# Output stores at the tail of the GpSimd DMA program of the tree-attention kernel, with group 9 cut into several DMAs

A Trainium2 kernel in Tile, reviewed for correctness before it was run.

## The reference

~~~python
import numpy as np
def setup_inputs():
    batch, heads, seq, dim = 8, 12, 512, 64
    depth = int(np.log2(seq))
    return {
        "Q": np.random.randn(batch, heads, seq, dim).astype(np.float32),
        "K": np.random.randn(batch, heads, seq, dim).astype(np.float32),
        "V": np.random.randn(batch, heads, seq, dim).astype(np.float32),
    }
def reference(Q: np.ndarray, K: np.ndarray, V: np.ndarray) -> np.ndarray:
    batch, heads, seq, dim = Q.shape
    scale = 1.0 / np.sqrt(dim)
    mask = np.zeros((seq, seq))
    for i in range(seq):
        mask[i, i] = 1
        parent = i
        while parent > 0:
            parent = (parent - 1) // 2
            mask[i, parent] = 1
    scores = np.einsum('bhqd,bhkd->bhqk', Q, K) * scale
    scores = scores + (1 - mask) * (-1e9)
    weights = np.exp(scores - np.max(scores, axis=-1, keepdims=True))
    weights = weights / (np.sum(weights, axis=-1, keepdims=True) + 1e-10)
    return np.einsum('bhqk,bhkd->bhqd', weights, V).astype(np.float32)
import numpy as _np_drawn
_drawn = setup_inputs
def setup_inputs():
    _np_drawn.random.seed(105976188)
    return _drawn()
~~~

## The kernel before

This version passed the check below.

~~~python
from contextlib import ExitStack
import numpy as np
import ml_dtypes
import concourse.bass as bass
import concourse.tile as tile
from concourse import bass_utils, mybir
from concourse._compat import with_exitstack
CODE = 2048.0
CODE_ROWS = 40
NOUT = 11
BEHIND = 56
UNITS = (
    ("A", 0), ("B", 0), ("L", 3), ("L", 1), ("A", 3), ("B", 3),
    ("T", 0), ("T", 3), ("T", 2), ("T", 1),
    ("A", 2), ("B", 2), ("L", 0), ("L", 2), ("A", 1), ("B", 1),
)
ROWS = {"T": 0, "L": 32, "A": 64, "B": 96}
WUNITS = (
    ("A", 3), ("B", 3), ("L", 1), ("L", 3), ("A", 0), ("B", 0),
    ("T", 1), ("T", 3), ("T", 0), ("T", 2),
    ("A", 2), ("B", 2), ("L", 0), ("L", 2), ("A", 1), ("B", 1),
)
MIXED = {1: 0, 3: 1, 0: 2, 2: 3}
LEAVES = {3: 0, 0: 1, 2: 2, 1: 3}
TOP = 6
TILE2 = (0, 12, 10, 2)
WTILE2 = (2, 12, 10, 0)
SELF = (2, 3, 2, 3)
ORDER = (2, 0, 3, 1)
PLACE = (1, 3, 0, 2)
VTILE = ((0, 0), (1, 0), (2, 0), (1, 1), (2, 1))
WVTILE = ((0, 0), (1, 0), (1, 1), (2, 0), (2, 1))
def _psum_unit(u):
    return 9 * (u % 2) + u // 2
def _slot_layout(t):
    found = sorted((_psum_unit(u), ROWS[kind]) for u, (kind, s) in enumerate(UNITS) if s == t)
    return [r for _, r in found], [u for u, _ in found]
def _rows(kind, parity):
    if parity and kind in "AB":
        return 64 + "AB".index(kind) + 2 * np.arange(32)
    return ROWS[kind] + np.arange(32)
def _nodes(u0, units=UNITS, parity=False):
    return np.concatenate([4 * _rows(kind, parity) + t for kind, t in units[u0:u0 + 4]])
def _path(n):
    return [1.0 if c == "1" else -1.0 for c in bin(n + 1)[3:]]
def _mask_codes():
    k1 = np.zeros((64, 128), np.float32)
    q1 = np.zeros((64, 4, 128), np.float32)
    k2 = np.zeros((64, 128), np.float32)
    q2 = np.zeros((64, 4, 128), np.float32)
    k1w = np.zeros((64, 128), np.float32)
    k2w = np.zeros((64, 128), np.float32)
    def key(codes, row, bits, col, node):
        path = _path(node)
        assert len(path) <= bits
        codes[row:row + len(path), col] = np.array(path) * CODE
        codes[row + bits, col] = -len(path) * CODE
    def query(codes, row, bits, col, node):
        path = _path(node)[:bits]
        codes[(slice(row, row + len(path)),) + col] = path
        codes[(row + bits,) + col] = 1.0
    for c, node in enumerate(_nodes(TOP)):
        key(k1, 0, 7, c, node)
    for c, node in enumerate(_nodes(TOP, WUNITS)):
        key(k1w, 0, 7, c, node)
    for t in range(4):
        for c, node in enumerate(_nodes(TILE2[t])):
            key(k2, 10 * t, 9, c, node)
        for c, node in enumerate(_nodes(WTILE2[t], WUNITS, True)):
            key(k2w, 10 * t, 9, c, node)
        for p in range(128):
            node = 4 * p + t
            query(q1, 0, 7, (PLACE[t], p), node)
            if p >= 32:
                query(q2, 10 * (SELF[t] if p < 64 else t), 9, (PLACE[t], p), node)
    return np.concatenate([k1, q1.reshape(64, -1), k2, q2.reshape(64, -1), k1w, k2w], axis=1)
EYE = ((0, 1, 2), (2, 3, 2), (6, -2, -1), (0, 3, 2), (1, 2, 1))
def _eye_twice():
    return np.concatenate([np.eye(128, dtype=np.float32)] * 2, axis=1)
@with_exitstack
def kernel_body(
    ctx: ExitStack,
    tc: tile.TileContext,
    Q: bass.AP,
    K: bass.AP,
    V: bass.AP,
    out: bass.AP,
):
    nc = tc.nc
    B, H, S, D = Q.shape
    P = nc.NUM_PARTITIONS
    assert S == 512 and D == 64 and P == 128 and (B * H) % 4 == 0
    scale = float(1.0 / np.sqrt(D))
    NH = B * H
    NQ = NH // 4
    NP = 2 * NQ
    WIDE = 8
    KB, VB, VO = 8, 16, 8
    assert NH % VB == 0
    fp32 = mybir.dt.float32
    bf16 = mybir.dt.bfloat16
    int32 = mybir.dt.int32
    AF = mybir.ActivationFunctionType
    ALU = mybir.AluOpType
    Qr = Q.rearrange("b h (p t) d -> p (b h) (t d)", t=4)
    Kr = K.rearrange("b h (p t) d -> p (b h) (t d)", t=4)
    Qw, Kw = [
        x.rearrange("b (h2 hp) (r s) d -> (hp r) (b h2) (s d)", hp=2, s=8) for x in (Q, K)
    ]
    Vr = V.rearrange("b h (p t) d -> p (b h) (t d)", t=4)
    Or = out.rearrange("b h (p t) d -> p (b h) (t d)", t=4)
    perm_dram = nc.inline_tensor(_eye_twice().astype(ml_dtypes.bfloat16), name="tree_eye")
    code_dram = nc.inline_tensor(
        _mask_codes()[0:CODE_ROWS].astype(ml_dtypes.bfloat16), name="tree_codes"
    )
    ctx.enter_context(tc.manual_schedule())
    consts = ctx.enter_context(tc.tile_pool(name="consts", bufs=1))
    loads = ctx.enter_context(tc.tile_pool(name="loads", bufs=4))
    vloads = ctx.enter_context(tc.tile_pool(name="vloads", bufs=3))
    work = ctx.enter_context(tc.tile_pool(name="work", bufs=4))
    etpool = ctx.enter_context(tc.tile_pool(name="etpool", bufs=3))
    small = ctx.enter_context(tc.tile_pool(name="small", bufs=4))
    opool = ctx.enter_context(tc.tile_pool(name="opool", bufs=NOUT))
    psS = ctx.enter_context(tc.tile_pool(name="psS", bufs=1, space=bass.MemoryType.PSUM))
    psT = ctx.enter_context(tc.tile_pool(name="psT", bufs=1, space=bass.MemoryType.PSUM))
    psO = ctx.enter_context(tc.tile_pool(name="psO", bufs=1, space=bass.MemoryType.PSUM))
    ptile = consts.tile([P, 256], bf16)
    codes = consts.tile([P, 1536], bf16)
    first = {}
    for name, src in (("K", Kr), ("Q", Qr)):
        first[name] = consts.tile([P, 2, 4, D], fp32, name=f"first{name}")
    def first_load(eng, name, src):
        eng.dma_start(
            out=first[name][:, :, :, :].rearrange("p h t d -> p h (t d)"), in_=src[:, 0:2, :]
        )
    first_load(nc.sync, "K", Kr)
    nc.scalar.dma_start(out=ptile[:, :], in_=perm_dram.ap())
    first_load(nc.scalar, "Q", Qr)
    nc.sync.dma_start(out=codes[0:CODE_ROWS, :], in_=code_dram.ap())
    eye = ptile[:, 0:256]
    def eye_blocks(first, x, y):
        return bass.AP(
            eye.tensor, eye.offset + 32 * first,
            [list(eye.ap[0]), [32 * x, 2], [32 * y, 2], [1, 32]],
        )
    qperm, *perms = [eye_blocks(*e) for e in EYE]
    k1code = codes[:, 0:128]
    q1code = codes[:, 128:640]
    k2code = codes[:, 640:768]
    q2code = codes[:, 768:1280]
    k1wide = codes[:, 1280:1408]
    k2wide = codes[:, 1408:1536]
    idle = consts.tile([P, 512], bf16)
    nc.vector.memset(idle[:, :], 0.0)
    warm = small.tile([P, 1], fp32, name="warm")
    nc.vector.memset(warm[:, :], 0.0)
    nc.scalar.activation(out=warm[:, :], in_=warm[:, :], func=AF.Exp, scale=scale)
    nc.scalar.copy(out=codes[64:64 + CODE_ROWS, 0:1280], in_=codes[0:CODE_ROWS, 0:1280])
    NV = 2
    NE = 3
    vts, e2s = [], []
    for n in range(NE):
        e2_n = consts.tile([P, 2, 4, 128], bf16, name=f"e2_{n}")
        nc.vector.memset(e2_n[:, :, :, 0:32], 0.0)
        e2s.append(e2_n)
    for n in range(NV):
        vt_n = [
            consts.tile([P, VB, k, D + 2], bf16, name=f"vt{n}_{part}")
            for part, k in enumerate((1, 2, 2))
        ]
        for vt_part in vt_n:
            nc.vector.memset(vt_part[:, :, :, D:D + 1], 1.0)
        vts.append(vt_n)
    qsts, ksts, vsts = {}, {}, {}
    issued = {(name, h) for name in ("kst", "qst") for h in (0, 1)}
    qTs, kTs, kqs, obs, ets, ofs = {}, {}, {}, {}, {}, {}
    ktp = psT.tile([P, 32, 32], bf16, name="ktp")
    qtp = psT.tile([P, 32, 32], bf16, name="qtp")
    def load(kept, pool, name, size, src, h0, n):
        b = h0 // size
        issued.update((name, h) for h in range(h0, h0 + n))
        if b not in kept:
            kept[b] = pool.tile([P, size, 4, D], bf16, name=name)
        return nc.gpsimd.dma_start(
            out=kept[b][:, h0 % size:h0 % size + n, :, :].rearrange("p h t d -> p h (t d)"),
            in_=src[:, h0:h0 + n, :],
        )
    def load_qk(kept, name, narrow, wide, h0, n):
        if h0 < 2 * WIDE:
            return load(kept, loads, name, KB, narrow, h0, n)
        b = h0 // KB
        issued.update((name, h) for h in range(h0, h0 + n))
        if b not in kept:
            kept[b] = loads.tile([P, KB, 4, D], bf16, name=name)
        return nc.gpsimd.dma_start(
            out=kept[b][:, h0 % KB:h0 % KB + n, :, :].rearrange(
                "p (g x) t d -> p g (x t d)", x=2
            ),
            in_=wide[:, h0 // 2:(h0 + n) // 2, :],
        )
    def load_k(h0, n):
        return load_qk(ksts, "kst", Kr, Kw, h0, n)
    def load_q(h0, n):
        return load_qk(qsts, "qst", Qr, Qw, h0, n)
    def head(i, a):
        return 2 * i + a if i < WIDE else 4 * (i // 2) + i % 2 + 2 * a
    def load_v(h0, n):
        assert h0 + n <= VB
        issued.update((part, h) for part in ("upper", "even", "odd") for h in range(h0, h0 + n))
        return load(vsts, vloads, "vst", VB, Vr, h0, n)
    def load_rows(o, *names):
        if o not in vsts:
            vsts[o] = vloads.tile([P, VB, 4, D], bf16, name="vst")
        for name in names:
            p0, n, row, step = {"even": (0, 32, 64, 2), "odd": (32, 32, 65, 2), "upper": (64, 64, 0, 1)}[name]
            issued.update((name, h) for h in range(VB * o, VB * o + VB))
            nc.gpsimd.dma_start(
                out=vsts[o][p0:p0 + n, :, :, :].rearrange("p h t d -> p h (t d)"),
                in_=Vr[row:row + step * (n - 1) + 1:step, VB * o:VB * o + VB, :],
            )
    def needs(part, o, h0, h1, *names):
        assert all((name, VB * o + h) in issued for name in names for h in range(h0, h1)), (part, o)
        issued.update(("vt", part, VB * o + h) for h in range(h0, h1))
    def stepped(src, step):
        return bass.AP(
            src.tensor, src.offset, [list(src.ap[0]), list(src.ap[1]), [step * D, 2], [1, D]]
        )
    def spread(copy, o, part, h0, h1):
        vt, vst = vts[o % NV], vsts[o]
        if o:
            h = slice(h0, h1)
            if part in range(6, 10):
                needs(part, o, h0, h1, "upper")
                j = part - 6
                src = vst[64:96, h, WUNITS[TOP + j][1], :]
                dst = vt[0][32 * j:32 * j + 32, h, 0, 0:D]
            elif part == "M":
                needs(part, o, h0, h1, "upper", "even", "odd")
                src, dst = vst[:, h, 2:4, :], vt[2][:, h, :, 0:D]
            elif part == "X":
                assert all(("vt", "M", VB * o + k) in issued for k in range(h0, h1))
                needs(part, o, h0, h1, "upper")
                src, dst = vst[96:128, h, 0:2, :], vt[2][64:96, h, :, 0:D]
            elif part == "Y":
                needs(part, o, h0, h1, "even", "odd")
                src, dst = vst[0:64, h, 0:2, :], vt[1][64:128, h, :, 0:D]
            else:
                needs(part, o, h0, h1, "upper")
                q, slot = {"Z0": (0, 1), "Z1": (32, 3)}[part]
                src = stepped(vst[96:128, h, slot, :], -1)
                dst = vt[1][q:q + 32, h, :, 0:D]
        elif part < 4:
            needs(part, o, h0, h1, "upper")
            pair, slot, step = ((2, 0, 3), (2, 2, -1), (1, 3, -3), (1, 1, 1))[part]
            src = stepped(vst[32:64, h0:h1, slot, :], step)
            dst = vt[pair][32 * part:32 * part + 32, h0:h1, :, 0:D]
        elif part < 6:
            needs(part, o, h0, h1, "even", "odd")
            r = part - 4
            src = vst[64:128, h0:h1, r:3 + r:2, :]
            dst = vt[1 + r][64 * r:64 * r + 64, h0:h1, :, 0:D]
        else:
            needs(part, o, h0, h1, "upper")
            j = part - 6
            src = vst[0:32, h0:h1, UNITS[TOP + j][1], :]
            dst = vt[0][32 * j:32 * j + 32, h0:h1, 0, 0:D]
        if copy != nc.vector.tensor_copy:
            dst, src = dst.bitcast(int32), src.bitcast(int32)
        return copy(out=dst, in_=src)
    PARTS = ((0, 1, 2, 3, 4, 5, 6, 7, 8, 9), ("M", "X", "Y", "Z0", "Z1", 6, 7, 8, 9))
    def spread_top(o, h0=0, h1=VB):
        for part in range(6, 10):
            spread(nc.gpsimd.tensor_copy, o, part, h0, h1)
    def spread_pool(*pieces):
        for piece in pieces:
            spread(nc.gpsimd.tensor_copy, *piece)
    q1wide, q2wide = [q.rearrange("p (c u) -> p u c", u=2) for q in (q1code, q2code)]
    def transpose_one(dst, i, a, t, units, st, perm):
        step = units[1] - units[0]
        if units[2] - units[1] == step:
            dst = dst[64 * a:64 * a + 64, units[0]:units[3] + 1:step, :]
        else:
            gap = units[2] - units[0]
            dst = dst[64 * a:64 * a + 64, units[0]:units[0] + 2 * gap, :].rearrange(
                "p (x y) c -> p x y c", x=2
            )[:, :, 0:2, :]
        h = head(i, a)
        nc.tensor.transpose(out=dst, in_=st[h // KB][:, h % KB, t, :], identity=perm)
    def narrow_copy(i, k, src):
        src = bass.AP(src.tensor, src.offset, [list(src.ap[0]), [32, 8], [9 * 32, 2], [1, 32]])
        nc.vector.tensor_copy(
            out=kqs[i][:, k, 0:16, :].rearrange("p (x y) c -> p x y c", y=2), in_=src
        )
    def narrow_k(i):
        for t in range(4):
            for a in range(2):
                transpose_one(ktp, i, a, t, _slot_layout(t)[1], ksts, perms[t])
        kqs[i] = kq = work.tile([P, 2, 20, 32], bf16, name="kq")
        kTs[i] = kq[:, 0, 0:16, :]
        qTs[i] = kq[:, 1, 0:16, :].rearrange("p (t u) c -> p t (u c)", t=4)
        narrow_copy(i, 0, ktp)
    def narrow_q(i):
        for x, t in enumerate(ORDER):
            for a in range(2):
                transpose_one(
                    qtp, i, a, t, [2 * x, 2 * x + 1, 2 * x + 9, 2 * x + 10], qsts, qperm,
                )
        narrow_copy(i, 1, qtp)
    def columns(src, first, *dims):
        src = src[:, first:first + 1]
        return bass.AP(src.tensor, src.offset, [list(src.ap[0])] + [list(d) for d in dims])
    def slots(st, i):
        return st[2 * i // KB].rearrange("p (g x) t d -> p g (x t) d", x=2)
    def wide_k(i):
        kp = ktp.rearrange("p u c -> p (u c)")
        st = slots(ksts, i)
        for u in range(2):
            for t in range(4):
                mixed = 64 * MIXED[t] + 32 * u
                leaves = 512 + 64 * LEAVES[t] + 32 * u
                for a in range(2):
                    nc.tensor.transpose(
                        out=columns(
                            kp[64 * a:64 * a + 64, :], mixed, (256, 2), (leaves - mixed, 2), (1, 32)
                        ),
                        in_=st[:, 2 * i % KB // 2 + a, 4 * u + t, :],
                        identity=ptile[:, 0:128],
                    )
        kk = work.tile([P, 2, 20, 32], bf16, name="kq")
        flat = kk.rearrange("p b u c -> p (b u c)")
        for b in range(2):
            kTs[i + b] = kk[:, b, :, :]
        nc.vector.tensor_copy(
            out=columns(flat, 32 * TOP, (640, 2), (32, 4), (2, 16), (1, 2)),
            in_=columns(kp, 0, (256, 2), (64, 4), (1, 16), (32, 2)),
        )
        nc.vector.tensor_copy(
            out=columns(flat, 64, (320, 4), (32, 2), (2, 16), (1, 2)),
            in_=columns(kp, 16, (128, 4), (64, 2), (1, 16), (32, 2)),
        )
        nc.vector.tensor_copy(
            out=columns(flat, 0, (320, 4), (128, 2), (1, 64)),
            in_=columns(kp, 512, (128, 4), (64, 2), (1, 64)),
        )
    def wide_q(i):
        qp = qtp.rearrange("p u c -> p (u c)")
        halves = qp.rearrange("p (b c) -> p b c", b=2)
        st = slots(qsts, i)
        for u in range(2):
            for x, t in enumerate(ORDER):
                c = 256 * u + 64 * x
                for a in range(2):
                    nc.tensor.transpose(
                        out=halves[64 * a:64 * a + 64, :, c:c + 64],
                        in_=st[:, 2 * i % KB // 2 + a, 4 * u + t, :],
                        identity=ptile[:, 0:128],
                    )
        qq = work.tile([P, 2, 20, 32], bf16, name="kq")
        for b in range(2):
            qTs[i + b] = qq[:, b, 0:16, :].rearrange("p (t u) c -> p t (u c)", t=4)
        nc.vector.tensor_copy(
            out=qq[:, :, 0:16, :].rearrange("p b u c -> p b (u c)"), in_=halves
        )
    def turn(name, i):
        heads = [head(i + b, a) for b in range(2 if i >= WIDE else 1) for a in range(2)]
        assert all((name, h) in issued for h in heads), (name, i)
        {"kst": (narrow_k, wide_k), "qst": (narrow_q, wide_q)}[name][i >= WIDE](i)
        return i + (2 if i >= WIDE else 1)
    def keys(i, a, u):
        return kTs[i][64 * a:64 * a + 64, u:u + 4, :].rearrange("p u c -> p (u c)")
    def scores1(i):
        sp = psS.tile([P, 2, 512], fp32, name="s1")
        for a in range(2):
            nc.tensor.matmul(
                out=sp[:, a, :],
                lhsT=(k1code if i < WIDE else k1wide)[64 * a:64 * a + CODE_ROWS, :],
                rhs=(q1code[64 * a:64 * a + CODE_ROWS, :] if i < WIDE
                     else q1wide[64 * a:64 * a + CODE_ROWS, :, :]),
                start=True, stop=False,
            )
        for a in range(2):
            nc.tensor.matmul(
                out=sp[:, a, :], lhsT=keys(i, a, TOP),
                rhs=qTs[i][64 * a:64 * a + 64, :, :].rearrange("p t c -> p (t c)"),
                start=False, stop=True,
            )
        et = etpool.tile([P, 2, 4, 128], bf16, name="e1")
        nc.scalar.activation(
            out=et[:, :, :, :].rearrange("p a t c -> p (a t c)"),
            in_=sp[:, :, :].rearrange("p a c -> p (a c)"),
            func=AF.Exp, scale=scale,
        ) if i < WIDE else nc.scalar.activation(
            out=et[:, :, :, :].rearrange("p a t (r u) -> p a (t r) u", u=2),
            in_=sp[:, :, :].rearrange("p a (u c) -> p a c u", u=2),
            func=AF.Exp, scale=scale,
        )
        ets[i] = et
    def scores2_wide(i):
        sp = psS.tile([P, 2, 4, 128], fp32, name="s2")
        flat = sp[:, :, :, :].rearrange("p a t c -> p a (t c)").rearrange(
            "p a (u c) -> p a u c", u=2
        )
        qT = qTs[i].rearrange("p t c -> p (t c)").rearrange("p (u c) -> p u c", u=2)
        for a in range(2):
            nc.tensor.matmul(
                out=flat[:, a, :, :].rearrange("p u (t c) -> p u t c", t=4)[:, :, :, 16:64],
                lhsT=k2wide[64 * a:64 * a + CODE_ROWS, :],
                rhs=q2wide[64 * a:64 * a + CODE_ROWS, :, :].rearrange(
                    "p u (t c) -> p u t c", t=4
                )[:, :, :, 16:64],
                start=True, stop=False,
            )
        for t, lo, hi in ((2, 16, 96), (0, 96, 128), (3, 144, 224), (1, 224, 256)):
            for a in range(2):
                nc.tensor.matmul(
                    out=flat[:, a, :, lo:hi], lhsT=keys(i, a, WTILE2[t]),
                    rhs=qT[64 * a:64 * a + 64, :, lo:hi], start=False, stop=t == 1,
                    skip_group_check=t in (2, 3),
                )
        for a in range(2):
            nc.scalar.activation(
                out=e2s[i % NE][:, a, :, 32:128].rearrange("p t (r u) -> p t r u", u=2),
                in_=flat[:, a, :, :].rearrange("p u (t r) -> p t r u", t=4)[:, :, 16:64, :],
                func=AF.Exp, scale=scale,
            )
    def scores2(i):
        if i >= WIDE:
            return scores2_wide(i)
        sp = psS.tile([P, 2, 4, 128], fp32, name="s2")
        flat = sp[:, :, :, :].rearrange("p a t c -> p a (t c)")
        for a in range(2):
            nc.tensor.matmul(
                out=sp[:, a, :, 32:128], lhsT=k2code[64 * a:64 * a + CODE_ROWS, :],
                rhs=q2code[64 * a:64 * a + CODE_ROWS, :].rearrange(
                    "p (t c) -> p t c", t=4
                )[:, :, 32:128],
                start=True, stop=False,
            )
        for t, lo, hi in ((2, 32, 192), (0, 192, 256), (3, 288, 448), (1, 448, 512)):
            for a in range(2):
                nc.tensor.matmul(
                    out=flat[:, a, lo:hi], lhsT=keys(i, a, TILE2[t]),
                    rhs=qTs[i][64 * a:64 * a + 64, :, :].rearrange("p t c -> p (t c)")[:, lo:hi],
                    start=False, stop=t == 1, skip_group_check=t in (2, 3),
                )
        nc.scalar.activation(
            out=e2s[i % NE][:, :, :, 32:128].rearrange("p a t c -> p (a t) c"),
            in_=sp[:, :, :, 32:128].rearrange("p a t c -> p (a t) c"),
            func=AF.Exp, scale=scale,
        )
    def values(i):
        if i < NP - 1:
            obs[i] = ob = psO.tile([P, 2, 512], fp32, name="ob")
        else:
            obs[i] = ob = psS.tile([P, 2, 512], fp32, name="s1")
        e1, e2, vt = ets[i], e2s[i % NE], vts[(head(i, 0) // VB) % NV]
        vtile = VTILE if i < WIDE else WVTILE
        assert all(("vt", n, head(i, a)) in issued for n in PARTS[i >= WIDE] for a in range(2))
        def product(e, a, t, tile_v, lo=0, hi=128, **flags):
            nc.tensor.matmul(
                out=ob[lo:hi, a, 65 * t:65 * t + 65],
                lhsT=e[:, a, PLACE[t], lo:hi],
                rhs=vt[vtile[tile_v][0]][:, head(i, a) % VB, vtile[tile_v][1], 0:D + 1],
                **flags,
            )
        def halves(a):
            for t in (0, 1):
                product(e2, a, t, 1 + SELF[t], 0, 64, start=False, stop=t == 1)
                product(e2, a, t, 1 + t, 64, 128, start=False, stop=t == 1)
        for a in range(2):
            for t in range(4):
                product(e1, a, t, 0, start=t == 0, stop=False)
            for t in (2, 3):
                product(e2, a, t, 1 + t, start=False, stop=False)
            if i == NP - 1:
                halves(a)
        if i < NP - 1:
            for a in range(2):
                halves(a)
    def norm(i):
        g = head(i, 0) // VO
        if g not in ofs:
            ofs[g] = opool.tile([P, VO, 4, D], fp32, name="of")
        o4 = obs[i][:, :, 0:260].rearrange("p a (t c) -> p a t c", c=D + 1)
        rec = small.tile([P, 2, 4, 1], fp32, name="rec")
        for a, n in ((0, 2),) if i < NP - 1 else ((0, 1), (1, 1)):
            nc.vector.reciprocal(out=rec[:, a:a + n, :, :], in_=o4[:, a:a + n, :, D:D + 1])
            first, last, step = head(i, a) % VO, head(i, a + n - 1) % VO, head(i, 1) - head(i, 0)
            nc.vector.tensor_tensor(
                out=ofs[g][:, first:last + 1:step, :, :],
                in0=o4[:, a:a + n, :, 0:D],
                in1=rec[:, a:a + n, :, :].to_broadcast([P, n, 4, D]),
                op=ALU.mult,
            )
    def store(eng, h0, n, step=1, p0=0, p1=P):
        g, f = divmod(h0, VO)
        return eng.dma_start(
            out=Or[p0:p1, h0:h0 + step * (n - 1) + 1:step, :],
            in_=ofs[g][p0:p1, f:f + step * (n - 1) + 1:step, :, :].rearrange(
                "p h t d -> p h (t d)"
            ),
        )
    APART, APART_AT, APART_ROWS = 76, 41, (0, 64, 91, 116, P)
    def store_apart():
        for p0, p1 in zip(APART_ROWS, APART_ROWS[1:]):
            store(nc.sync, APART, 4, 1, p0, p1)
    def pool_program():
        ops = [
            (load_k, 2, 2), (load_q, 2, 2), (load_v, 0, 4), (load_v, 4, 4),
            (load_k, 4, 2), (load_k, 6, 2), (load_q, 4, 2), (load_k, 8, 4),
            (load_q, 6, 2), (load_q, 8, 4), (load_v, 8, 8), (load_k, 12, 4),
            (load_q, 12, 4), (load_k, 16, 4), (load_rows, 1, "upper"),
            (load_q, 16, 4), (load_rows, 1, "even"), (load_k, 20, 4), (load_rows, 1, "odd"),
            (load_q, 20, 4), (load_k, 24, 8), (load_q, 24, 4), (load_rows, 2, "upper"),
            (load_q, 28, 4), (load_k, 32, 4), (load_rows, 2, "even", "odd"),
            (load_q, 32, 8), (load_k, 36, 4), (load_rows, 3, "upper"),
            (spread_pool, (1, "Z0", 8, 16), (1, "Z1", 8, 16)),
            (load_k, 40, 8), (load_q, 40, 8), (load_rows, 3, "even", "odd"),
            (spread_top, 2, 0, 16), (spread_pool, (2, "Z0", 0, 16), (2, "Z1", 0, 16)),
            (load_q, 48, 4), (spread_pool, (2, "X", 0, 8)),
            (load_k, 48, 8), (spread_pool, (2, "X", 8, 16)),
            (load_q, 52, 4), (load_rows, 4, "upper"), (spread_top, 3, 0, 16),
            (load_k, 56, 8), (load_q, 56, 8), (load_rows, 4, "even", "odd"),
            (spread_pool, (3, "X", 0, 8), (3, "Z0", 0, 16), (3, "Z1", 0, 16), (3, "X", 8, 16)),
            (load_rows, 5, "upper"), (store, nc.gpsimd, 0, VO),
        ]
        loaded, stored = 88, 1
        for h in range(64, NH, KB):
            top = [(spread_top, h // VB + 0)] if h % VB == 8 and 4 <= h // VB + 0 < NH // VB else []
            ops += [(load_k, h, KB)] + top + [(load_q, h, KB)]
            while loaded < min(h + 32, NH):
                names = ("even", "odd") if loaded % VB else ("upper",)
                ops.append((load_rows, loaded // VB) + names)
                loaded += KB
            if top:
                o = h // VB
                ops.append((spread_pool, (o, "X", 0, 16), (o, "Z0", 0, 16), (o, "Z1", 0, 16)))
            while VO * stored + VO + BEHIND <= h + KB:
                ops.append((store, nc.gpsimd, VO * stored, VO))
                stored += 1
        for g in range(stored, NH // VO - 1):
            ops.append((store, nc.gpsimd, VO * g, APART - VO * g if g == APART // VO else VO))
        return ops
    def ready(op, i):
        f, args = op[0], op[1:]
        if f in (load_k, load_q):
            return 2 * (i + 3) >= args[0] + args[1] - 4 * KB
        if f is load_v:
            return True
        if f is load_rows:
            return 2 * i >= VB * (args[0] - 2)
        if f is spread_pool:
            tops = [(("vt", "M", VB * o + h) in issued) for o, part, h0, h1 in args if part == "X"
                    for h in range(h0, h1)]
            return 2 * i >= VB * (args[0][0] + 1 - NV) and all(tops)
        if f is spread_top:
            return 2 * i >= VB * (args[0] + 1 - NV)
        return 2 * i >= args[1] + args[2]
    BY_VECTOR = {
        0: [(0, 2, 0, 8), (0, 7, 0, 4), (0, 1, 0, 8), (0, 6, 0, 8), (0, 3, 0, 8), (0, 9, 0, 8)],
        1: [(0, 0, 4, 8)],
        2: [(0, 7, 4, 16), (0, 4, 8, 12)],
        3: [(0, 5, 8, 16), (0, 2, 8, 16), (0, 3, 8, 16)],
        4: [(0, 0, 8, 16)],
        5: [(0, 9, 12, 16)],
        6: [(0, 4, 12, 16)],
        7: [(1, "M", 0, 8), (1, "Y", 0, 8), (1, 7, 0, 8)],
        8: [(1, "X", 0, 8), (1, 8, 0, 8), (1, 9, 0, 8)],
        9: [(1, "M", 8, 16)],
        10: [(1, "Y", 8, 16), (1, 7, 8, 16)],
        11: [(1, "X", 8, 16), (1, 8, 8, 16)],
        12: [(2, "M", 0, 8)],
        14: [(2, "M", 8, 16)],
        15: [(2, "Y", 0, 8)],
        16: [(2, "Y", 8, 16)],
        18: [(3, "M", 0, 8)],
        20: [(3, "M", 8, 16)],
        22: [(3, "Y", 0, 8)],
        24: [(3, "Y", 8, 16)],
    }
    BY_SCALAR = {
        0: [(0, 8, 0, 8), (0, 5, 0, 8), (0, 0, 0, 4), (0, 4, 0, 8)],
        3: [(0, 8, 8, 16), (0, 6, 8, 16)],
        4: [(0, 9, 8, 12), (0, 1, 8, 16)],
        6: [(1, 6, 0, 8)],
        7: [(1, "Z0", 0, 8)],
        8: [(1, "Z1", 0, 8)],
        9: [(1, 6, 8, 16)],
        12: [(1, 9, 8, 16)],
    }
    STEADY_VECTOR = {0: [("M", 0, 8)], 2: [("M", 8, 16)], 4: [("Y", 0, 8)], 6: [("Y", 8, 16)]}
    def spread_by(copy, table, steady, i):
        o, j = divmod(i, 8)
        todo = table.get(i, [])
        if 4 <= o + 1 < NH // VB:
            todo = todo + [(o + 1,) + piece for piece in steady.get(j, [])]
        for args in todo:
            spread(copy, *args)
    program = pool_program()
    def pool(i):
        while program and ready(program[0], i):
            op = program.pop(0)
            op[0](*op[1:])
    def spin(name, n):
        pool, shape = (psS, [P, 2, 512]) if name == "s1" else (psO, [P, 2, 512])
        tile = pool.tile(shape, fp32, name=name)
        for _ in range(n):
            nc.tensor.matmul(
                out=tile[:, 0, :], lhsT=idle[:, 0:128], rhs=idle[:, :], start=True, stop=True
            )
    spin("s1", 9)
    for kept, name, src in ((ksts, "kst", "K"), (qsts, "qst", "Q")):
        kept[0] = loads.tile([P, KB, 4, D], bf16, name=name)
        nc.vector.tensor_copy(out=kept[0][:, 0:2, :, :], in_=first[src][:, :, :, :])
    FIRST = ['KSQ', 'SXKQXDVAKQ', 'SVKQ', 'SKQAV', 'KSVXQA', 'SAKQVDW', 'SKDVQ', 'SVD', 'SVDKQX']
    pool(-1)
    kdone, qdone = turn("kst", 0), turn("qst", 0)
    valued = False
    for i in range(NP + 1):
        steps = FIRST[i] if i < len(FIRST) else "SVK" if i % 2 else "SVQ"
        for step in steps:
            if step == "S" and i < NP:
                scores1(i)
                scores2(i)
            if step == "V" and i >= 1:
                values(i - 1)
                norm(i - 1)
                valued = True
            if step == "K" and kdone < NP:
                kdone = turn("kst", kdone)
            if step == "Q" and qdone < NP:
                qdone = turn("qst", qdone)
            if step == "W":
                nc.scalar.copy(
                    out=codes[64:64 + CODE_ROWS, 1280:1536], in_=codes[0:CODE_ROWS, 1280:1536]
                )
            if step == "X":
                spin("s1" if valued else "ob", 2)
            if step == "D":
                spread_by(nc.vector.tensor_copy, BY_VECTOR, STEADY_VECTOR, i)
            if step == "A":
                spread_by(nc.scalar.copy, BY_SCALAR, {}, i)
        if "D" not in steps:
            spread_by(nc.vector.tensor_copy, BY_VECTOR, STEADY_VECTOR, i)
        if "A" not in steps:
            spread_by(nc.scalar.copy, BY_SCALAR, {}, i)
        pool(i)
        if i == APART_AT:
            store_apart()
        if i >= NP - 3 and i < NP:
            store(nc.sync, head(i - 1, 0), 2, 2)
    assert not program
    store(nc.sync, head(NP - 1, 0), 1)
    store(nc.scalar, head(NP - 1, 1), 1)
_INS = ['Q', 'K', 'V']
_OUTS = [((8, 12, 512, 64), 'float32')]
def kernel(**inputs):
    import numpy as _np
    import concourse.bacc as _bacc
    import concourse.tile as _tile
    from concourse import mybir as _mybir
    from concourse.bass_utils import run_bass_kernel_spmd as _run
    nc = _bacc.Bacc("TRN2", target_bir_lowering=False, num_devices=1)
    arrays, args = {}, []
    for name in _INS:
        a = _np.ascontiguousarray(inputs[name])
        if a.dtype.kind in "iu":
            a = a.astype(_np.int64)
        arrays[f"in_{name}_dram"] = a
        args.append(nc.dram_tensor(f"in_{name}_dram", a.shape, _mybir.dt.from_np(a.dtype), kind="ExternalInput").ap())
    for i, (shape, dtype) in enumerate(_OUTS):
        dt = _mybir.dt.from_np(_np.dtype(dtype))
        args.append(nc.dram_tensor(f"out_{i}_dram", shape, dt, kind="ExternalOutput").ap())
    with _tile.TileContext(nc) as tc:
        kernel_body(tc, *args)
    r = _run(nc, [arrays], core_ids=[0])
    got = tuple(r.results[0][f"out_{i}_dram"] for i in range(len(_OUTS)))
    return got[0]
~~~

## The change

The change reshapes the write-back of output group 9 (heads 72 to 75) on the GpSimd queue. Instead of one four-head DMA over 128 partitions, heads 72 and 73 leave in six DMAs over uneven partition ranges given by `SPLIT_ROWS`, and heads 74 and 75 leave in a seventh. The aim is to let the first half go out one step earlier, in smaller pieces, near the end of the kernel. Heads 76 to 79 stay with `store_apart` on the sync queue.

~~~diff
--- before.py
+++ after.py
@@ -500,8 +500,9 @@
                 "p h t d -> p h (t d)"
             ),
         )
     APART, APART_AT, APART_ROWS = 76, 41, (0, 64, 91, 116, P)
+    SPLIT_ROWS = (0, 25, 27, 61, 67, 84, P)
     def store_apart():
         for p0, p1 in zip(APART_ROWS, APART_ROWS[1:]):
             store(nc.sync, APART, 4, 1, p0, p1)
     def pool_program():
@@ -538,9 +539,14 @@
             while VO * stored + VO + BEHIND <= h + KB:
                 ops.append((store, nc.gpsimd, VO * stored, VO))
                 stored += 1
         for g in range(stored, NH // VO - 1):
-            ops.append((store, nc.gpsimd, VO * g, APART - VO * g if g == APART // VO else VO))
+            if g == APART // VO:
+                for p0, p1 in zip(SPLIT_ROWS, SPLIT_ROWS[1:]):
+                    ops.append((store, nc.gpsimd, VO * g, 2, 1, p0, p1))
+                ops.append((store, nc.gpsimd, VO * g + 2, APART - VO * g - 2))
+            else:
+                ops.append((store, nc.gpsimd, VO * g, VO))
         return ops
     def ready(op, i):
         f, args = op[0], op[1:]
         if f in (load_k, load_q):
~~~

## The check

The check is the build for the chip, then a run in the instruction-level simulator with its race detector on. The run must end, and the outputs must be finite and agree with the reference within bounds. The ways it can end:

A. it passes
B. a data race: two accesses to the same memory (SBUF, PSUM or DRAM) that nothing orders, a PSUM bank conflict among them
C. a semaphore race: a wait that different increments can meet, or an increment or clear that is not ordered with a wait and can change what the wait sees
D. deadlock or hang: instructions wait on each other for ever, whether the build finds the cycle, the simulator stops, or the run times out
E. NaN or inf turns up in an output or on the way
F. wrong values: finite, but they differ from the reference by more than the check allows
G. a read of memory that was never written or still holds another tile's data, or an access out of bounds
H. the build refuses the kernel: no space, an operand or instruction that the hardware rules do not allow, or a check of the builder such as low-precision accumulation
I. the chip stops the program with an error

## The review, before the run

**When the new stores are issued.** This is the riskiest place. `pool(i)` pops operations while `ready` holds. For a store the test is `return 2 * i >= args[1] + args[2]`.

For `(store, nc.gpsimd, 72, 2, 1, p0, p1)` the test is 2i >= 74, so i = 37 passes. The old single store needed 2i >= 76, so i = 38.

The queue must actually have reached these pieces by then:
- The last loads (h = 88) need i >= 29.
- `(spread_pool, (5, "X", 0, 16), ...)` needs "M" of block 5. `STEADY_VECTOR` issues that at i = 32 and i = 34.
- Stores for g = 4 to 7 need at most i = 32, and g = 8 needs 2i >= 72, so i = 36.

At i = 36 the pieces fail the test (72 < 74). At i = 37 they are at the front, and all six are issued.

**What has been written at i = 37.** The trip runs `norm(i - 1)`, so the newest is `norm(36)`. For wide pairs, `head` returns `4 * (i // 2) + i % 2 + 2 * a`:
- Pair 36 holds heads 72 and 74.
- Pair 37 holds heads 73 and 75.

`norm(36)` creates `ofs[9]` and writes `first:last + 1:step` = 0:3:2, which is columns 0 and 2. Head 73 is column 1, and `norm(37)` writes it only at i = 38.

The six DMAs read `ofs[9][p0:p1, 0:2, :, :]`, so half of what they read has no earlier writer in the program. Tile orders accesses as they are traced: there is no producer for column 1 to wait on, and `norm(37)` becomes a later write that waits for the read. Nothing repairs the order. No later store covers head 73 again.

For wide pairs and an even end, the inequality is sound only when the range ends on a multiple of four heads, because two wide pairs together fill four consecutive heads. All older wide-group pool stores met that: ends at multiples of eight, and 76. The final two-head stores on sync pass step 2 and so match one pair. The new range 72 to 73 does neither.

**What the read finds.** `opool` has `bufs=NOUT` = 11, and `ofs[9]` is the tenth tile. If it has a fresh slot, column 1 was never written and holds the NaN fill. If it takes a released slot, the bytes belong to an earlier group and the simulator refuses the read. Either way it is a read before write. If the DMA merely carries NaN through, it would be seen as NaN in head 73 of the output.

**Checked and safe.**
- `SPLIT_ROWS` runs 0, 25, 27, 61, 67, 84, 128, with no gap or overlap.
- The piece's arguments match `store(eng, h0, n, step, p0, p1)`. DRAM columns are 72:74 and SBUF columns 0:2, both in bounds with equal shapes.
- Odd start partitions suit a DMA; `APART_ROWS` already uses 91 and 116.
- `(store, nc.gpsimd, 74, 2)` needs i = 38. `norm(37)` has by then written 75, and `norm(36)` wrote 74.
- `store_apart` at i = 41 covers 76 to 79, written by pairs 38 and 39.
- Output coverage is complete: g = 10 stores 80 to 87, and the tail stores cover 88 to 95. No two DMAs write the same output bytes.
- Six more DMAs on the GpSimd queue add no wait cycle; all loads precede them.
- PSUM, masks, exponentials and `values` are untouched.
- dtype is fp32 on both sides, so there is no cast.

**Races and semaphores.** Tile generates the waits. The early reads and `norm(37)`'s later write are ordered as write after read, so the race detector has nothing unordered to report.

**Least trusted place:** `ops.append((store, nc.gpsimd, VO * g, 2, 1, p0, p1))` together with the store branch of `ready`.

Chances: A 3%, B 2%, C 1%, D 2%, E 32%, F 3%, G 55%, H 2%, I 0%.

Forecast: G.

## The result

The version read memory that it had not written, or went out of bounds.

~~~text
RuntimeError: Attempt to read data for sbuf tensor of_2730 (id: 174) accessed memory that's partially uninitialized
~~~

## The repair

A later version passed the same check. Against the failing version:

~~~diff
--- before.py
+++ after.py
@@ -561,7 +561,7 @@
             return 2 * i >= VB * (args[0][0] + 1 - NV) and all(tops)
         if f is spread_top:
             return 2 * i >= VB * (args[0] + 1 - NV)
-        return 2 * i >= args[1] + args[2]
+        return 2 * i >= -(-(args[1] + args[2]) // 4) * 4
     BY_VECTOR = {
         0: [(0, 2, 0, 8), (0, 7, 0, 4), (0, 1, 0, 8), (0, 6, 0, 8), (0, 3, 0, 8), (0, 9, 0, 8)],
         1: [(0, 0, 4, 8)],
~~~

## Why

The fault is a readiness test that counts heads as if they finished in numerical order, applied to a range that ends in the middle of a group of four.

The change queues six pieces with `ops.append((store, nc.gpsimd, VO * g, 2, 1, p0, p1))`. With g = 9 each piece covers heads 72 and 73, so it reads columns 0 and 1 of `ofs[9]`. Their test is the unchanged line `return 2 * i >= args[1] + args[2]`, that is 2i >= 74. It fails at i = 36 (72) and holds at i = 37 (74).

Nothing ahead of them in the queue holds them back beyond that. The spread of block 5 waits for its second "M" piece at i = 34, and the store of group 8 needs 2i >= 72, so it goes at i = 36.

In trip 37 the steps run `values(i - 1)` and `norm(i - 1)` before `pool(i)`, so the newest finished pair is 36. For wide pairs `head` returns `4 * (i // 2) + i % 2 + 2 * a`. Pair 36 is heads 72 and 74, and pair 37 is heads 73 and 75. `norm(36)` creates `ofs[9]` and writes `first:last + 1:step` = 0:3:2, columns 0 and 2. Column 1 is first written by `norm(37)`, in trip 38.

Each of the six DMAs therefore reads one written column and one that no earlier instruction wrote. Tile has no producer to wait for on column 1. It can only make the later write in `norm(37)` wait for the read. That matches the tool's words for a tile named "of": "accessed memory that's partially uninitialized".

The test was sound for the older pool stores, whose ranges end at multiples of eight or at 76. In the wide part two consecutive pairs together fill four heads, so the first 2i heads are all finished only when i is even.

The repair changes one line to `return 2 * i >= -(-(args[1] + args[2]) // 4) * 4`, which rounds the end up to a multiple of four. For the six pieces 74 becomes 76, so they wait for i = 38, after `norm(37)` has written column 1. This is a cure: the read now has a real writer before it. Every other pool store already ends on a multiple of four, so its trip does not move. The six pieces now go in the same trip as the seventh store, so the one-trip head start that the failing test gave them is gone.

`SPLIT_ROWS`, the uneven partition cuts and the seventh store have nothing to do with the fault. They stay in the version that passed.

The message names neither the instruction, the partitions nor the column. It does not say which piece tripped first, and the link from `of_2730` to `ofs[9]` rests on the tile's name and the count above.

## On a chip

Yes, by the code: the six DMAs would send whatever bytes lay in column 1 of `ofs[9]` to head 73 of the output, and no later store writes that head again, so the result would be wrong with no error to mark it. This is not run on a chip.

## The review in hindsight

The review named the fault and its letter. The deciding step was to set the trip at which `ready` passes (i = 37) beside the two heads that `norm(36)` writes, 72 and 74, instead of trusting the count of 2i heads. It then saw why the older stores were safe: their ranges end on a multiple of four, and the repair rounds the end that the test uses up to such a multiple.

One point stayed open that the message narrows. The review allowed either a fresh slot or one that still held an earlier group's bytes. The tool reports uninitialized memory, which fits `ofs[9]` as the tenth tile in a pool of eleven.

It also gave 32% to NaN, on the supposition that the DMA might carry the fill through. The simulator stopped at the read itself.

## What to carry to other kernels

When a store is cut into smaller ranges, recheck the test that releases it: a count of finished items does not say which items are finished when they finish out of the order of their numbers and a range can end inside the interleaving. Map each index of the new range to the instruction that writes it and to the trip in which that instruction is emitted. Tile orders a read after writes that come earlier in the program; a read emitted before its writer gets no wait for it.
